# A change to a kernel

A Trainium2 kernel in Tile. Each change is traced through the code before it is run; then its result is given, and at the end why.

## The inputs

From the reference program:

~~~python
D_MODEL = 1024
BATCH = 1
SEQ = 256
DEPTH = 2
CHUNK = 64
Q_BLOCK = 128
RMS_EPS = 1e-6
CONV_WIDTH = 4
MLA_HEADS = 4
MLA_NOPE = 128
MLA_ROPE = 64
MLA_V = 128
MLA_QK_DIM = MLA_NOPE + MLA_ROPE
MLA_Q_RANK = 512
MLA_KV_RANK = 256
MLA_WIDTH = MLA_HEADS * MLA_V
MLA_SCALE = MLA_QK_DIM ** -0.5
ROPE_THETA = 10000.0
LRU_WIDTH = 512
LRU_BLOCKS = 8
LRU_BLOCK = LRU_WIDTH // LRU_BLOCKS
LRU_C = 8.0
GDN_HEADS = 4
GDN_DK = 128
GDN_DV = 128
GDN_WIDTH = GDN_HEADS * GDN_DV
D_MIX = MLA_WIDTH + LRU_WIDTH + GDN_WIDTH
IN_WIDTHS = (MLA_Q_RANK, MLA_KV_RANK, MLA_ROPE, LRU_WIDTH, LRU_WIDTH, GDN_HEADS * GDN_DK, GDN_HEADS * GDN_DK, GDN_WIDTH, GDN_WIDTH, GDN_HEADS, GDN_HEADS)
D_IN = sum(IN_WIDTHS)
D_FF_DENSE = 2816
N_EXPERTS = 8
TOP_K = 2
D_FF_EXPERT = 3584
N_DENSE = (DEPTH + 1) // 2
N_MOE = DEPTH // 2
kernel_name = "hybrid_mla_rglru_gdn_moe_trunk"
~~~

The reference program's inputs, by name, type and shape:

~~~text
x: float32 [1, 256, 1024]
positions: int32 [1, 256]
mix_norm: float32 [2, 1024]
w_in: float32 [2, 1024, 3912]
mla_q_norm: float32 [2, 512]
mla_w_uq: float32 [2, 512, 768]
mla_kv_norm: float32 [2, 256]
mla_w_ukv: float32 [2, 256, 1024]
mla_q_head_norm: float32 [2, 192]
mla_k_head_norm: float32 [2, 192]
mla_out_norm: float32 [2, 512]
lru_conv_w: float32 [2, 4, 512]
lru_conv_b: float32 [2, 512]
lru_w_a: float32 [2, 8, 64, 64]
lru_b_a: float32 [2, 512]
lru_w_x: float32 [2, 8, 64, 64]
lru_b_x: float32 [2, 512]
lru_lambda: float32 [2, 512]
lru_out_norm: float32 [2, 512]
gdn_conv_w: float32 [2, 4, 1536]
gdn_a_log: float32 [2, 4]
gdn_dt_bias: float32 [2, 4]
gdn_out_norm: float32 [2, 128]
w_out: float32 [2, 1536, 1024]
ffn_norm: float32 [2, 1024]
dense_w_gate: float32 [1, 1024, 2816]
dense_w_up: float32 [1, 1024, 2816]
dense_w_down: float32 [1, 2816, 1024]
router_w: float32 [1, 1024, 8]
moe_w_gate: float32 [1, 8, 1024, 3584]
moe_w_up: float32 [1, 8, 1024, 3584]
moe_w_down: float32 [1, 8, 3584, 1024]
~~~

## The kernel

This version passes the check below. Parts that the changes do not touch are left out, as marked.

~~~python
from contextlib import ExitStack
import numpy as np
import concourse.bass as bass
import concourse.tile as tile
from concourse import mybir
F32 = mybir.dt.float32
F32R = mybir.dt.float32r
BF16 = mybir.dt.bfloat16
I32 = mybir.dt.int32
AF = mybir.ActivationFunctionType
ALU = mybir.AluOpType
AX = mybir.AxisListType
PSUM = bass.MemoryType.PSUM
P = 128
D = 1024
S = 256
NT = S // P
KD = D // P
# ... lines 19 to 25 left out
KF = FF // P
NE = 8
FE = 3584
NG = FE // 512
# ... lines 30 to 52 left out
    1: """
        gdn_in! stats stats gdn_in stats! gdn_in gdn_in! gdn_in gdn_in gdn_in! gdn_in! gdn_in gdn_in gdn_in!
        gdn_in gdn_in gdn_in gdn_in gdn_in gdn_in! gdn_in! prm! misc gdn_in lru_in misc gdn gdn gdn! gdn!
        lru_in gdn gdn gdn! gdn! gdn gdn! gdn! gdn lru_in gdn! gdn! gdn! lru_in gdn lru_in! gdn! gdn gdn gdn
        lru_in gdn gdn! lru_in gdn! gdn! gdn! lru_in lru_out lru_out! lru_out lru_in lru_out mla_in! mla_in!
        lru_out lru_out lru_out! mla_in attn! mla_in! mla_in mla_in! mla_qkv mla_in mla_qkv! mla_qkv! mla_in
        mla_in mla_qkv mla_qkv mla_qkv mla_qkv mla_qkv zgate mla_qkv! mla_qkv mla_qkv mla_qkv mla_qkv!
        mla_qkv! mla_qkv mla_qkv attn attn! attn attn! mla_qkv attn! zgate attn attn! zgate attn! attn zgate
        zgate wo1 attn gdn_out! wo1 gdn_out! gdn_out wo1 attn! wo1 wo0 wo0 wo0 wo0 wo2! wo2 wo1 wo2! free
        wo2 wo0 wo2
    """.split(),
}
HL2 = 2
# ... lines 66 to 71 stand in the diff
GROUPS = ((1, 2), (3, 4), (5, 6), (7,))
YB = 6
PRM = [
    ("mixg", 8), ("ffng", 8), ("qng", 4), ("kvng", 2), ("lcw", 16), ("lcb", 4), ("lba", 4), ("lbx", 4),
    ("log", 4), ("gcw", 48), ("gog", 1), ("qhn", 1), ("khn", 1), ("qhr", 64), ("khr", 64), ("alog", 4),
    ("dtb", 4), ("mog", 512), ("wa", 512), ("wx", 512),
]
CST = [
    ("ident", 128), ("tri", 128), ("suf", 128), ("neg", 128), ("lev", 5 * 32), ("id32", 32), ("iota", 128), ("ifreq", 32),
    ("before", 64), ("lam", 8), ("rw", 64),
]
def _offsets(spec):
    o, r = {}, 0
# ... lines 85 to 91 left out
def body(tc, A, out, layers=DEPTH):
    nc = tc.nc
    V, SC, G, SY = nc.vector, nc.scalar, nc.gpsimd, nc.sync
    keep = tc.keep_in_program_order
    pinned = [False]
    class Ordered:
        def _emit(self, f, *a, **k):
            i = f(*a, **k)
            if pinned[0]:
                pinned[0] = False
                keep(i)
            return i
        def matmul(self, *a, **k):
            return self._emit(nc.tensor.matmul, *a, **k)
        def transpose(self, *a, **k):
            return self._emit(nc.tensor.transpose, *a, **k)
    T = Ordered()
    top = ExitStack()
    uid = [0]
    def nm(s):
        uid[0] += 1
        return f"{s}_{uid[0]}"
    def mk(pool, shape, dt, tag):
        return pool.tile(shape, dt, tag=tag, name=nm(tag))
    with top:
# ... lines 117 to 123 left out
        pgd = psum.enter_context(tc.tile_pool(name="pgd", bufs=3, space=PSUM))
        ptp = psum.enter_context(tc.tile_pool(name="ptp", bufs=2, space=PSUM))
        pmm = psum.enter_context(tc.tile_pool(name="pmm", bufs=3, space=PSUM))
        wide = [(pmm, "mm"), (pgd, "gd")]
        def x_split():
            return [mk(xp, [P, KD, S], F32R, x) for x in ("xh", "xl")]
# ... lines 130 to 134 left out
        def load_prm_rest(l):
            keep(SY.dma_start(prm[l][:, NPRM_A:NPRM], A["prm"][l][:, NPRM_A:]))
        def C(name):
            o, w = CST_OFF[name]
            return cst[:, o:o + w]
# ... lines 140 to 142 left out
        xT = mk(rawp, [P, 2048], F32, "raw").rearrange("p (k t) -> p k t", k=KD)
        load_prm(0)
        SY.dma_start(xT[:, :KD // 2], A["xT"][:, :KD // 2])
        posi = mk(cpool, [P, NT], I32, "posi")
        def load_cst():
            keep(SY.dma_start(cst, A["cst"]))
            keep(SY.dma_start(posi, A["pos"]))
# ... lines 150 to 153 left out
        ident = C("ident")
        def warm(pool, tag, n, kept=False):
            ps = mk(pool, [P, 512], F32, tag)
            for _ in range(n):
                i = T.matmul(ps[:, :P], lhsT=ones, rhs=ones, start=True, stop=True)
                if kept:
                    keep(i)
        def rsqrt_into(dst, src, scale, eps):
            n = list(src.shape)
            V.tensor_scalar(dst, src, scale, eps, ALU.mult, ALU.add)
            G.tensor_tensor(out=dst, in0=dst, in1=mhalf[:, 0:1].to_broadcast(n) if len(n) == 2 else
                            mhalf[:, 0:1].unsqueeze(2).to_broadcast(n), op=ALU.pow)
        def softplus_into(dst, x, n):
# ... lines 167 to 169 left out
            SC.activation(e, ax, AF.Exp, scale=-1.0)
# ... lines 171 to 185 left out
        def open_raw2():
            raw2 = top.enter_context(tc.tile_pool(name="raw2", bufs=RAW2))
            hl2.append(top.enter_context(tc.tile_pool(name="hl2", bufs=HL2)))
# ... lines 189 to 191 left out
        hl2, gp, head = [], [], []
        def ht_tile(tag):
            return gp[-1].tile([P, 512], F32R, tag=tag, name=nm(tag), bufs=2)
        def load(src, n=2048, halves=False):
            kind = head.pop(0) if head else "1"
            if kind not in "12":
# ... lines 198 to 201 left out
                else:
                    bufs = [ht_tile(x) for _ in range(2) for x in ("hth", "htl")]
                w = n // len(bufs)
                bufs = [b.bitcast(F32) for b in bufs]
                for q, b in enumerate(bufs):
# ... lines 207 to 212 left out
            if rawi[0] == 1 or halves:
                keep(SY.dma_start(t[:, :n // 2], src[:, :n // 2]))
                if rawi[0] == 1:
                    keep(SY.dma_start(xT[:, KD // 2:], A["xT"][:, KD // 2:]))
# ... lines 217 to 220 left out
        def split(pieces):
# ... lines 222 to 226 left out
            at = 0
            for w in pieces:
                c = slice(at, at + w.shape[1])
                at += w.shape[1]
                SC.activation(h[:, c], w, AF.Copy)
                V.tensor_tensor(out=lo[:, c], in0=w, in1=h[:, c].bitcast(F32), op=ALU.subtract)
            return h[:, :n], lo[:, :n]
        def chunk(src, nk, cols, halves=False):
            parts = []
            for half in early.pop() if early else load(src, nk * cols, halves):
# ... lines 237 to 240 left out
                parts += [(h[:, k], lo[:, k]) for k in range(kn)]
            return parts
# ... lines 243 to 246 left out
        def proj_steps(parts, xh, xl, pool, tag):
            ps = mk(pool, [P, 2, S], F32, tag)
            n = len(parts)
            for k, (h, lo) in enumerate(parts):
# ... lines 251 to 260 left out
        def proj(parts, xh, xl, pool, tag):
            g = proj_steps(parts, xh, xl, pool, tag)
# ... lines 263 to 267 left out
        warm(ptp, "tp", 24)
# ... lines 269 to 272 left out
        def setup():
            V.tensor_scalar_mul(lam_n, C("lam"), -1.0)
# ... lines 275 to 280 left out
            for t in range(NT):
                V.tensor_scalar_mul(ang[:, t], C("ifreq"), posf[:, t:t + 1])
            twopi = 2.0 * np.pi
            c1 = 6.28125
            c2 = float(np.float32(np.round((twopi - c1) * 2.0 ** 22) / 2.0 ** 22))
            c3 = float(np.float32(twopi - c1 - c2))
            magic = 12582912.0
            k = small.tile([P, NT, 32], F32, tag="rk", name="rk", bufs=1)
            V.tensor_scalar(k, ang, float(np.float32(1.0 / twopi)), magic, ALU.mult, ALU.add)
# ... lines 290 to 292 left out
            pi = float(np.nextafter(np.float32(np.pi), np.float32(0)))
            cosa = small.tile([P, NT, 32], F32, tag="cosa", name="cosa", bufs=1)
            V.tensor_scalar_add(cosa, ang, float(np.float32(np.pi / 2)))
            V.tensor_scalar(k, cosa, float(np.float32(np.pi)), -float(np.float32(twopi)), ALU.is_gt, ALU.mult)
# ... lines 297 to 300 left out
        def gain_split(xh, xl, gain):
            for k in range(KD):
                SC.activation(xh[:, k], xT[:, k], AF.Copy, scale=gain[:, k:k + 1])
                V.scalar_tensor_tensor(xl[:, k], xT[:, k], gain[:, k:k + 1], xh[:, k].bitcast(F32),
                                       ALU.mult, ALU.subtract)
# ... lines 306 to 311 left out
        def norm_stats(rbc, rtok, ps_pool, ps_tag):
            sq = mk(rawp, [P, 2048], F32, "raw")
            sqv = sq.rearrange("p (k t) -> p k t", k=KD)
            for k in range(0, KD, 2):
                SC.activation(sqv[:, k:k + 2], xT[:, k:k + 2], AF.Square)
            return token_stats(sqv, KD, 1.0 / D, rtok, rbc, ps_pool, ps_tag)
        def token_stats(sqv, nk, scale, rtok, rbc, ps_pool, ps_tag, to_sbuf=True):
            red = small.tile([P, S], F32, tag="red", name=nm("red"), bufs=1)
            if nk == KD:
# ... lines 321 to 330 left out
            rsqrt_into(rtok, ps[:, 0:NT], scale, EPS)
# ... lines 332 to 335 left out
            for t in range(NT):
                T.matmul(psb[:, t * P:(t + 1) * P], lhsT=rtok[:, t:t + 1].to_broadcast([P, P]), rhs=ident,
# ... lines 338 to 340 left out
            SC.activation(rbc, psb[:, :S], AF.Copy)
            return rbc
        def bc(ap, shape, axis):
            return ap.unsqueeze(axis).to_broadcast(shape)
        def mixer(l):
            with ExitStack() as st:
                st_m = st.enter_context(ExitStack())
                mp = st_m.enter_context(tc.tile_pool(name=f"mix{l}", bufs=1))
                def b2k(shape=None, tag="g2k", dt=F32, bufs=8):
                    return mp.tile(shape or [P, 4, P], dt, tag=tag, name=nm(tag), bufs=bufs)
                def yhl(tag):
                    return mk(yp, [P, 1024], F32R, "y").rearrange("p (k t) -> p k t", k=4)
                def m4k(tag="m4k", dt=F32, shape=None, bufs=9):
                    return mp.tile(shape or [P, 4, S], dt, tag=tag, name=nm(tag), bufs=bufs)
                def on_act(site):
                    return site in ON_ACT[l]
                def copy(site, dst, src, scale=None):
                    if on_act(site):
                        SC.activation(dst, src, AF.Copy, scale=1.0 if scale is None else scale)
                    elif scale is None:
                        V.tensor_copy(dst, src)
                    else:
                        V.tensor_scalar_mul(dst, src, scale)
                def by_head(site, dst, src, factor):
                    if on_act(site):
                        for h in range(HEADS):
                            SC.activation(dst[:, h], src[:, h], AF.Copy, scale=factor[:, h:h + 1])
# ... lines 368 to 382 left out
                def stats():
                    if l == 0:
                        load_cst()
                    yield from norm_stats(rbc, rtok, ptp, "tp")
                def w_in(i):
                    ps = yield from proj_steps(chunk(A["win"][l, i], KD, 256), xh, xl, pmm, "mm")
# ... lines 389 to 391 left out
                def conv4(cb, co, wname, blk0, bias=None):
                    w = R(l, wname)
                    for b in range(2):
                        c0 = (blk0 + b) * 4
                        SC.activation(co[:, b], cb[:, b, 0:S], AF.Identity, scale=w[:, c0:c0 + 1],
# ... lines 397 to 414 left out
                def w_out(part, yh, yl):
                    for half in range(2):
                        parts = chunk(A["wout"][l, 2 * part + half], 4, 512)
# ... lines 418 to 428 left out
                def misc():
                    rawm = mk(rawp, [P, 2048], F32, "raw")
                    SY.dma_start(rawm[:, :KD * 72], A["wmisc"][l])
                    mh, ml = split([rawm[:, :KD * 72]])
                    mh = mh.rearrange("p (k c) -> p k c", k=KD)
# ... lines 434 to 471 left out
                def gdn():
# ... lines 473 to 495 left out
                    for t in range(NT):
                        pg = mk(pgd, [P, HEADS, P], F32, "gd")
# ... lines 498 to 690 left out
                def lru_out():
# ... lines 692 to 701 left out
                    prb = yield from token_stats(ge, 4, 1.0 / 512, rl, True, ptp, "tp", to_sbuf=False)
# ... lines 703 to 705 left out
                def mla_in():
# ... lines 707 to 714 left out
                    def gsplit(src, nk, gname):
                        h = yhl("h")
                        lo = yhl("l")
                        for k in range(nk):
                            gcol_ = R(l, gname)[:, k:k + 1]
                            SC.activation(h[:, k], src[:, k], AF.Copy, scale=gcol_)
                            V.scalar_tensor_tensor(lo[:, k], src[:, k], gcol_, h[:, k].bitcast(F32),
                                                   ALU.mult, ALU.subtract)
# ... lines 723 to 728 left out
                    yield from token_stats(cq, 4, 1.0 / 512, rcq, None, ptp, "tp")
                    SC.activation(ckv[:, 0:2], ckv[:, 0:2], AF.Square)
                    yield from token_stats(ckv[:, 0:2], 2, 1.0 / 256, rkv, None, ptp, "tp")
# ... lines 732 to 735 left out
                def mla_qkv():
# ... lines 737 to 741 left out
                    for j, name in enumerate(("qhr", "khr")):
# ... lines 743 to 751 left out
                    def rope(x, nh, j, t):
# ... lines 753 to 757 left out
                        G.tensor_tensor(out=ro[:, :, 0], in0=m1[:, :, 0:32], in1=m2[:, :, 32:64], op=ALU.subtract)
                        G.tensor_tensor(out=ro[:, :, 1], in0=m1[:, :, 32:64], in1=m2[:, :, 0:32], op=ALU.add)
                        return ro.rearrange("p a b c -> p a (b c)")
                    def to_channels(site, src, n, dst, gain):
                        pt = mk(ptp, [P, n, P], F32, "tp")
                        for h in range(n):
                            T.transpose(pt[:, h], src[:, h * P:(h + 1) * P], ident)
                        copy(site, dst, pt, gain)
                    pb = mk(pgd, [P, NT, HEADS, 64], F32, "gd")
                    turned = []
                    for t in range(NT):
                        tsl = slice(t * P, (t + 1) * P)
# ... lines 770 to 796 left out
                    for t in range(NT):
                        tsl = slice(t * P, (t + 1) * P)
# ... lines 799 to 808 left out
                        s2 = small.tile([P, 64], F32, tag="s2k", name=nm("s2k"), bufs=1)
# ... lines 810 to 822 left out
                        ro = rope(tm[:, t, 0:64].unsqueeze(1), 1, 1, t)
                        kr = b2k([P, HEADS, 64], "rp", bufs=RP)
                        V.tensor_tensor(out=kr, in0=ro.to_broadcast([P, HEADS, 64]), in1=bc(n1, [P, HEADS, 64], 2),
# ... lines 826 to 828 left out
                def attn():
                    nonlocal ah, al
                    sm = m4k()
                    for t in range(NT):
                        nk = (t + 1) * P
                        tsl = slice(t * P, (t + 1) * P)
# ... lines 835 to 852 left out
                        for h in range(HEADS):
                            SC.activation(smv[:, h], smv[:, h], AF.Exp, bias=mx[:, h:h + 1], scale=SCALE,
# ... lines 855 to 857 left out
                        for kt in range(t + 1):
                            yield
                            pt = mk(ptp, [P, HEADS, P], F32, "tp")
                            for h in range(HEADS):
                                T.transpose(pt[:, h], sm[:, h, kt * P:(kt + 1) * P], ident)
                            copy("pT", pT[:, kt], pt)
# ... lines 864 to 881 left out
                        pt = mk(ptp, [P, HEADS, P], F32, "tp")
                        for h in range(HEADS):
                            T.transpose(pt[:, h], of[:, h * P:(h + 1) * P], ident)
                        SC.activation(ah[:, :, tsl], pt, AF.Copy)
                        V.tensor_tensor(out=al[:, :, tsl], in0=pt, in1=ah[:, :, tsl].bitcast(F32), op=ALU.subtract)
                def zgate():
# ... lines 888 to 892 left out
                    SC.activation(zs, zs, AF.Silu)
                def gdn_out():
# ... lines 895 to 897 left out
                    for t in range(NT):
                        tsl = slice(t * P, (t + 1) * P)
                        yield
                        pt = mk(ptp, [P, HEADS, P], F32, "tp")
                        for h in range(HEADS):
                            T.transpose(pt[:, h], gy[t][:, h], ident)
                        yt = b2k()
                        V.scalar_tensor_tensor(yt, pt, R(l, "gog"), zs[:, :, tsl], ALU.mult, ALU.mult)
                        SC.activation(gh[:, :, tsl], yt, AF.Copy)
                        V.tensor_tensor(out=gl[:, :, tsl], in0=yt, in1=gh[:, :, tsl].bitcast(F32), op=ALU.subtract)
# ... lines 908 to 941 left out
        def dense(l):
            with ExitStack() as st:
                fp = st.enter_context(tc.tile_pool(name=f"ffn{l}", bufs=1))
# ... lines 945 to 950 left out
                def gate(f, ps):
                    g1 = fp.tile([P, S], F32, tag="g1", name=nm("g1"), bufs=2)
                    V.tensor_tensor(out=g1, in0=ps[:, 0], in1=rbc, op=ALU.mult)
                    sg = fp.tile([P, S], F32, tag="sg", name=nm("sg"), bufs=2)
                    SC.activation(sg, g1, AF.Silu)
                    G.tensor_tensor(out=sg, in0=sg, in1=rbc, op=ALU.mult)
                    hd = fp.tile([P, S], F32, tag="hd", name=nm("hd"), bufs=2)
                    V.tensor_tensor(out=hd, in0=ps[:, 1], in1=sg, op=ALU.mult)
                    SC.activation(hh[:, f], hd, AF.Copy)
                    V.tensor_tensor(out=hl[:, f], in0=hd, in1=hh[:, f].bitcast(F32), op=ALU.subtract)
                waiting = []
                for f in range(KF):
                    waiting.append((f, proj(chunk(A["dgu"][f], KD, 256), xh, xl, *wide[f % 2])))
                    if f == 0:
                        stats = norm_stats(rbc, rtok, ptp, "tp")
# ... lines 966 to 973 left out
                for dp in range(4):
                    pd = [mk(pool, [P, S], F32, tag) for pool, tag in wide]
                    for k0 in range(0, KF, 8):
                        kn = min(8, KF - k0)
                        parts = chunk(A["ddn"][dp][:, k0 * 256:(k0 + kn) * 256], kn, 256)
                        for b in range(2):
                            for k in range(kn):
                                h, lo = parts[k]
# ... lines 982 to 986 left out
        def moe(l):
            psum.close()
            with ExitStack() as st:
                ep = st.enter_context(tc.tile_pool(name="moe", bufs=1))
                ptp = st.enter_context(tc.tile_pool(name="ptpe", bufs=2, space=PSUM))
                pgu = st.enter_context(tc.tile_pool(name="pgu", bufs=3, space=PSUM))
                pyp = st.enter_context(tc.tile_pool(name="pye", bufs=1, space=PSUM))
                rtok = mk(ep, [P, NT], F32, "ertok")
                acc = mk(ep, [P, NT, D], F32, "acc")
# ... lines 996 to 999 left out
                overi = mk(ep, [P, NE], I32, "overi")
                gain = mk(ep, [P, KD], F32, "gain")
                V.tensor_copy(gain, R(l, "ffng"))
                rwg = mk(ep, [P, KD, NE], F32, "rwg")
                V.tensor_tensor(out=rwg, in0=C("rw").rearrange("p (k e) -> p k e", k=KD), in1=bc(gain, [P, KD, NE], 2),
                                op=ALU.mult)
                idr = mk(ep, [P, P], F32R, "idr")
                V.tensor_copy(idr, ident)
                tri_b = mk(ep, [P, P], BF16, "tri_b")
                ones_b = mk(ep, [P, P], BF16, "ones_b")
                V.tensor_copy(tri_b, C("tri"))
                V.tensor_copy(ones_b, ones)
# ... lines 1012 to 1027 stand in the diff
                    for _, narrow in group:
                        dts = [F32] if narrow else [F32R, F32R]
                        xe.append([mk(yp, [P, 1024], dt, "y").rearrange("p (k c) -> p k c", k=KD) for dt in dts])
                    if first:
                        with tc.issue_after(oh_last.ins):
                            first()
# ... lines 1034 to 1042 stand in the diff
                                                   xe[j][0][:, kk].bitcast(F32), ALU.mult, ALU.subtract)
                    for kp in range(KD // per):
                        pg = mk(*((pyp, [P, per, n, P], F32, f"py{kp}") if first else (ptp, [P, per, n, P], F32, "tp")))
# ... lines 1046 to 1054 stand in the diff
                            evac(kp, pg, j)
                    def rest():
                        pt = mk(ptp, [P, n, S], F32, "tp")
                        for j in range(n):
                            for t in range(NT):
                                T.matmul(pt[:, j, t * P:(t + 1) * P], lhsT=oh[:, t, j], rhs=idr,
                                         start=True, stop=True)
                        SC.activation(ohT, pt, AF.Copy)
                        pr = mk(ptp, [P, n], F32, "tp")
                        for j in range(n):
                            for t in range(NT):
                                T.matmul(pr[:, j:j + 1], lhsT=oh[:, t, j].bitcast(F32), rhs=rtok[:, t:t + 1],
                                         start=t == 0, stop=t == 1)
                        V.tensor_copy(rs, pr)
                    return [(xe[j], ohT[:, j], rs[:, j:j + 1]) for j in range(n)], rest
                plog = mk(ptp, [P, NT, NE], F32, "tp")
                for k in range(KD):
                    for t in range(NT):
                        lg_last = T.matmul(plog[:, t], lhsT=xT[:, k, t * P:(t + 1) * P], rhs=rwg[:, k],
                                           start=k == 0 and t == 0, stop=k == KD - 1, skip_group_check=True)
# ... lines 1075 to 1077 left out
                lj = lg.unsqueeze(2).to_broadcast(sh)
                li = lg.unsqueeze(3).to_broadcast(sh)
# ... lines 1080 to 1083 left out
                V.tensor_tensor(out=eq, in0=lj, in1=li, op=ALU.is_equal)
                V.tensor_tensor(out=gt, in0=lj, in1=li, op=ALU.is_gt)
                V.tensor_tensor(out=eq, in0=eq, in1=C("before").rearrange("p (i j) -> p i j", i=NE)
                                .unsqueeze(1).to_broadcast(sh), op=ALU.mult)
# ... lines 1088 to 1091 left out
                ppos = mk(ptp, [P, NT, NE], F32, "tp")
# ... lines 1093 to 1096 left out
                def by_rows(hf, t):
                    pg = mk(pgu, [P, 512], F32, "gu")
                    for k in range(4):
                        T.transpose(pg[:, k * P:(k + 1) * P], xT[:, 4 * hf + k, t * P:(t + 1) * P], ident)
                    cs = slice(512 * hf, 512 * hf + 512)
                    SC.activation(xth[:, t, cs], pg, AF.Copy)
                    V.tensor_tensor(out=xtl[:, t, cs], in0=pg, in1=xth[:, t, cs].bitcast(F32), op=ALU.subtract)
                    SC.activation(acc[:, t, cs], pg, AF.Copy)
# ... lines 1105 to 1107 left out
                def more_rows():
                    with tc.issue_after(lg_last.ins):
                        for hf, t in ((0, 1), (1, 0), (1, 1)):
                            by_rows(hf, t)
                def late():
                    ssq = mk(ep, [P, NT, 2], F32, "ssq")
                    junk = mk(ep, [P, 512], F32, "junk")
                    for t in range(NT):
                        for hf in range(2):
                            SC.activation(junk, acc[:, t, 512 * hf:512 * hf + 512], AF.Square,
                                          accum_out=ssq[:, t, hf:hf + 1])
                    V.tensor_tensor(out=rtok, in0=ssq[:, :, 0], in1=ssq[:, :, 1], op=ALU.add)
                    rsqrt_into(rtok, rtok, 1.0 / D, EPS)
                    pcnt = mk(ptp, [P, NE], F32, "tp")
# ... lines 1122 to 1127 left out
                    for j in range(2):
                        V.tensor_scalar(pick[j], rank, float(j), None, ALU.is_equal)
# ... lines 1130 to 1132 left out
                    V.tensor_tensor(out=e2, in0=vals[1], in1=vals[0], op=ALU.subtract)
# ... lines 1134 to 1143 left out
                NO = NE - 1
# ... lines 1145 to 1150 left out
                def in_order(dst, src):
                    V.tensor_tensor(out=prod, in0=perm.unsqueeze(1).to_broadcast([P, NT, NO, NO]),
                                    in1=src[:, :, 1:NE].unsqueeze(2).to_broadcast([P, NT, NO, NO]), op=ALU.mult)
                    V.tensor_reduce(out=dst, in_=prod, axis=AX.X, op=ALU.add)
                def by_count(pcnt):
# ... lines 1156 to 1158 left out
                    order = mk(ep, [P, NO], F32, "order")
                    ci = cn[:, 1:NE].unsqueeze(2).to_broadcast(sq)
                    cj = cn[:, 1:NE].unsqueeze(1).to_broadcast(sq)
                    V.tensor_tensor(out=more, in0=ci, in1=cj, op=ALU.is_gt)
                    V.tensor_tensor(out=same, in0=ci, in1=cj, op=ALU.is_equal)
                    V.tensor_tensor(out=same, in0=same, in1=C("before").rearrange("p (i j) -> p i j", i=NE)[:, :NO, :NO],
                                    op=ALU.mult)
                    V.tensor_tensor(out=more, in0=more, in1=same, op=ALU.add)
                    V.tensor_reduce(out=order, in_=more, axis=AX.X, op=ALU.add)
                    V.tensor_scalar_add(order, order, 1.0)
                    iota = C("iota")[:, :NO]
                    V.tensor_tensor(out=perm, in0=order.unsqueeze(1).to_broadcast(sq),
                                    in1=iota.unsqueeze(2).to_broadcast(sq), op=ALU.is_equal)
                    eid = mk(ep, [P, 2, NO], F32, "eid")
                    for dst, src in ((eid[:, 0], iota), (eid[:, 1], cn[:, 1:NE])):
                        V.tensor_tensor(out=more, in0=perm, in1=src.unsqueeze(1).to_broadcast(sq), op=ALU.mult)
                        V.tensor_reduce(out=dst, in_=more, axis=AX.X, op=ALU.add)
# ... lines 1176 to 1197 stand in the diff
                def numbers():
                    _, got = nc.values_load_multi_w_load_instructions(
                        eidi[0:1, :], engines=(mybir.EngineType.SP,), min_val=1, max_val=NE - 1)
                    number.extend(got)
                def experts(again=None, skip=0):
                    chosen = list(range(NE)) if again is None else [again]
                    again = again is not None
                    with ExitStack() as s3:
                        raw_pools[:] = ring2
                        rawi[0] = len(ring2)
                        head[:] = () if again else list(HEAD)
                        hl_pools[:] = [hlp if x == "a" else hl2[0] for x in HLSEQ]
# ... lines 1210 to 1216 stand in the diff
                            for t in range(NT):
                                V.tensor_scalar_add(left[:, t:t + 1], slots[chosen[0]](t), -float(skip))
                            slots[chosen[0]] = lambda t: left[:, t:t + 1]
# ... lines 1220 to 1225 stand in the diff
                                    for hf in range(2):
                                        parts = take()
                                        for k in range(4):
                                            kk = 4 * hf + k
                                            for b in range(2):
                                                T.matmul(ps[HP * b:HP * b + HP, 256 * m:256 * m + 256],
                                                         lhsT=xe[0][:, kk, :HP], rhs=parts[k][:, 256 * b:256 * b + 256],
                                                         start=kk == 0, stop=kk == KD - 1)
                                    if m == 0:
                                        mid()
                                sg = sg[:, :256]
                                keep(SC.activation(sg, ps[:, :256], AF.Silu, scale=rs))
                                keep(V.scalar_tensor_tensor(sg, ps[:, 256:], rs, sg, ALU.mult, ALU.mult))
                                return sg
                            ps = []
                            for m in range(2):
                                ps.append(mk(pgu, [P, 512], F32, "gu"))
                                for hf in range(2):
                                    parts = take()
                                    for k in range(4):
                                        kk = 4 * hf + k
                                        mm3(ps[m], (xe[0][:, kk], xe[1][:, kk]), parts[k], kk == 0, kk == KD - 1)
                                if m == 0:
                                    mid()
                            keep(SC.activation(sg, ps[0], AF.Silu, scale=rs))
                            keep(V.scalar_tensor_tensor(sg, ps[1], rs, sg, ALU.mult, ALU.mult))
# ... lines 1252 to 1262 stand in the diff
                            keep(SC.activation(hth, pt, AF.Copy))
                            keep(V.tensor_tensor(out=htl, in0=pt, in1=hth.bitcast(F32), op=ALU.subtract))
                            return hth, htl
                        def down(i, gi, ht, py, mid=None):
                            for c in range(2):
                                if c and mid:
                                    mid()
                                parts = take()
# ... lines 1271 to 1283 stand in the diff
                            ohT = routed[i][1]
                            narrow = is_narrow(i)
                            gates = place(i)[1]
                            yh = mk(hl2[0], [P, 1024], F32R, "h")
# ... lines 1288 to 1304 stand in the diff
                                        SY.dma_start(out[t * P:(t + 1) * P, cs], acc[:, t, cs])
                        def fetch(group):
                            got, rest = gather([(slots[i], is_narrow(i)) for i in group])
                            rest()
                            return got
                        routed = dict(zip(chosen, fetch(chosen) if again else first0))
                        work = [(i, gi) for i in chosen for gi in range(NG) if is_narrow(i) or again]
                        broad = [(i, gi) for i in chosen for gi in range(NG) if not is_narrow(i) and not again]
                        at = [LEAD + j * (len(work) - LEAD) // len(broad) for j in range(len(broad))]
                        for j in reversed(range(len(broad))):
                            work.insert(at[j], broad[j])
                        coming = {} if again else {min(work.index((i, 0)) for i in g) - 2: g for g in GROUPS}
                        specs = []
                        def weights(name, i, *at):
                            if not i:
                                return A[name][(0, *at)]
# ... lines 1321 to 1327 stand in the diff
                        def fresh(name, i, at, nk, cols):
                            halves = not specs
                            if is_narrow(i):
                                got = []
                                for half in load(weights(name, i, *at), nk * cols, halves):
                                    for t in half:
                                        got += [t[:, c:c + cols] for c in range(0, t.shape[1], cols)]
                                return got
                            return chunk(weights(name, i, *at), nk, cols, halves)
                        def take():
                            while specs and len(ready) <= AHEAD:
                                if not again and taken[0] == LATE:
                                    finish()
                                if not number and ORDER[specs[0][1]] is not None:
                                    with tc.issue_after(loaded[-1].ins):
                                        numbers()
                                ready.append(fresh(*specs.pop(0)))
                                taken[0] += 1
                            return ready.pop(0)
                        last, pys, ht = None, {}, []
                        for n, (i, gi) in enumerate(work + [(None, None)]):
                            cur, ht = ht, []
                            def mid():
                                if last is not None:
                                    cur.extend(turn(last[0], last[2]))
                            if i is not None:
                                if n in coming:
                                    routed.update(zip(coming[n], fetch(coming[n])))
                                sg = gate_up(i, mid)
                            if last is not None:
                                li, lgi = last[:2]
                                if lgi == 0:
                                    pys[li] = [mk(pyp, [P, 512], F32, x)
                                               for x in (("py2",) if is_narrow(li) else ("py0", "py1"))]
                                py = pys[li]
                                down(li, lgi, cur, py, (lambda: ht.extend(turn(i, sg))) if (i, gi) == work[-1] else None)
                                if lgi == NG - 1:
                                    combine(li, py)
                            last = (i, gi, sg)
                number = []
                experts()
                rv = nc.values_load(cnt[0:1, 0:1], min_val=0, max_val=S)
# ... lines 1370 to 1376 stand in the diff
        for l in range(layers):
            mixer(l)
            if l % 2 == 0:
                dense(l)
            else:
                moe(l)
def layout(inp):
    f = {k: np.asarray(v) for k, v in inp.items()}
    c = np.ascontiguousarray
    L = DEPTH
    a = {}
    a["xT"] = c(f["x"][0].T.reshape(KD, P, S).transpose(1, 0, 2))
# ... lines 1389 to 1394 left out
    for l in range(L):
# ... lines 1396 to 1408 left out
        order = [w[:, j, h] for h in range(4) for j in (1, 0)] + [w[:, 2, h] for h in range(4)]
        put("gcw", np.stack(order, 0).transpose(2, 0, 1).reshape(P, 48))
# ... lines 1411 to 1430 left out
    putc("ident", np.eye(P))
# ... lines 1432 to 1438 left out
    putc("iota", row(np.arange(1, P + 1, dtype=np.float32)))
# ... lines 1440 to 1444 left out
    putc("rw", f["router_w"][0].reshape(KD, P, NE).transpose(1, 0, 2).reshape(P, 64))
# ... lines 1446 to 1448 left out
    seg = {n: np.arange(sp[q], sp[q + 1]) for q, n in enumerate(
# ... lines 1450 to 1453 left out
    a["win"] = c(w[:, :, perm].reshape(L, KD, P, 15, 256).transpose(0, 3, 2, 1, 4)).reshape(L, 15, P, 2048)
    misc = np.concatenate([seg[n] for n in ("kr", "ga", "gb")])
    a["wmisc"] = c(w[:, :, misc].reshape(L, KD, P, 72).transpose(0, 2, 1, 3)).reshape(L, P, KD * 72)
# ... lines 1457 to 1462 left out
    gu = np.stack([f["dense_w_gate"][0], f["dense_w_up"][0]], 1).reshape(KD, P, 2, KF, P)
    a["dgu"] = c(gu.transpose(3, 1, 0, 2, 4)).reshape(KF, P, 2048)
    a["ddn"] = c(f["dense_w_down"][0].reshape(KF, P, 4, 256).transpose(2, 1, 0, 3)).reshape(4, P, KF * 256)
    gu = np.stack([f["moe_w_gate"][0], f["moe_w_up"][0]], 0).reshape(2, NE, 2, 4, P, NG, 512)
    a["mgu"] = c(gu.transpose(1, 5, 0, 2, 4, 3, 6)).reshape(NE, NG, 2, 2, P, 2048)
    a["mdn"] = c(f["moe_w_down"][0].reshape(NE, KE // 2, 2, P, D).transpose(0, 1, 3, 2, 4)).reshape(
        NE, KE // 2, P, 2048)
    return a
def kernel(**inputs):
# ... lines 1472 to 1478 left out
    out = nc.dram_tensor("out", (S, D), F32, kind="ExternalOutput").ap()
# ... lines 1480 to 1482 left out
    return r.results[0]["out"].reshape(1, S, D)
~~~

## The check

Each version is built for the chip and then run in the instruction-level simulator with its race detector on. The run must end, and the outputs must be finite and agree with the reference within bounds. A version can fail by a data race, a semaphore race, a deadlock, NaN or inf, wrong values, a read of memory that it has not written, or a refusal by the build. The simulator fills memory that was never written with NaN and refuses most reads of bytes that still belong to an earlier tile. Tile gives a tile its slot at its first write; tiles of one tag take their slots in the order in which the code first writes them, while other ready work may be reordered; a deadlock over slots is found when the kernel is built.

## Change 1, to the kernel above

~~~diff
--- before.py
+++ after.py
@@ -66,6 +66,7 @@
 HL = 3
 LATE = 4
 HP = P // 2
+QP = P // 4
 NARROW = 4
 LEAD = 3
 ORDER = (None, 4, 0, 5, 1, 2, 6, 3)
@@ -1012,16 +1013,18 @@
                 def gather(group, first=None):
                     n = len(group)
                     per = 4 // n
-                    thin = n == 1 and group[0][1]
+                    thin = group[0][1] if n == 1 else 0
                     oh = mk(ep, [P, NT, n, P], F32R, "oh")
                     ohT = ep.tile([P, n, S], F32R, tag="ohT", name=nm("ohT"), bufs=2)
                     rs = ep.tile([P, n], F32, tag="rs", name=nm("rs"), bufs=2)
                     for t in range(NT):
                         for j, (slot, narrow) in enumerate(group):
                             if narrow:
+                                n_copies = P // narrow
                                 oh_last = V.tensor_scalar(
-                                    oh[:, t, j].rearrange("p (a c) -> p a c", a=2),
-                                    C("iota")[:, :HP].unsqueeze(1).to_broadcast([P, 2, HP]), slot(t), None, ALU.is_equal)
+                                    oh[:, t, j].rearrange("p (a c) -> p a c", a=n_copies),
+                                    C("iota")[:, :narrow].unsqueeze(1).to_broadcast([P, n_copies, narrow]),
+                                    slot(t), None, ALU.is_equal)
                             else:
                                 oh_last = V.tensor_scalar(oh[:, t, j], C("iota"), slot(t), None, ALU.is_equal)
                     xe = []
@@ -1034,9 +1037,9 @@
                     def evac(kp, pg, j):
                         for k in range(per):
                             kk = per * kp + k
-                            if group[j][1]:
-                                SC.activation(xe[j][0][:, kk, :HP], pg[:, k, j, :HP], AF.Copy,
-                                                    scale=gain[:, kk:kk + 1])
+                            w = group[j][1]
+                            if w:
+                                SC.activation(xe[j][0][:, kk, :w], pg[:, k, j, :w], AF.Copy, scale=gain[:, kk:kk + 1])
                                 continue
                             SC.activation(xe[j][0][:, kk], pg[:, k, j], AF.Copy, scale=gain[:, kk:kk + 1])
                             V.scalar_tensor_tensor(xe[j][1][:, kk], pg[:, k, j], gain[:, kk:kk + 1],
@@ -1046,9 +1049,9 @@
                         for k in range(per):
                             kk = per * kp + k
                             for q in range(2 * NT):
-                                T.matmul(pg[:, k, 0, :HP] if thin else pg[:, k].rearrange("p a b -> p (a b)"),
+                                T.matmul(pg[:, k, 0, :thin] if thin else pg[:, k].rearrange("p a b -> p (a b)"),
                                          lhsT=(xth, xtl)[q // NT][:, q % NT, kk * P:(kk + 1) * P],
-                                         rhs=oh[:, q % NT, 0, :HP] if thin else
+                                         rhs=oh[:, q % NT, 0, :thin] if thin else
                                          oh[:, q % NT].rearrange("p a b -> p (a b)"),
                                          start=q == 0, stop=q == 2 * NT - 1)
                         for j in range(n):
@@ -1176,22 +1179,23 @@
                     V.tensor_copy(eidi, eid[:, 0])
                     over = mk(ep, [P, NE], F32, "over")
                     V.tensor_scalar_add(over[:, 0:1], cn[:, 0:1], -float(HP))
-                    V.tensor_scalar_add(over[:, 1:1 + NARROW], eid[:, 1, :NARROW], -float(HP))
+                    V.tensor_scalar_add(over[:, 1:2], eid[:, 1, :1], -float(QP))
+                    V.tensor_scalar_add(over[:, 2:1 + NARROW], eid[:, 1, 1:NARROW], -float(HP))
                     V.tensor_scalar_add(over[:, 1 + NARROW:], eid[:, 1, NARROW:], -float(P))
                     V.tensor_scalar_max(over, over, 0.0)
                     V.tensor_copy(overi, over)
                     V.tensor_reduce(out=over[:, 0:1], in_=over, axis=AX.X, op=ALU.max)
                     V.tensor_copy(cnt, over[:, 0:1])
                     in_order(poss, posm)
-                def narrow_rank(i):
-                    return not i or ORDER[i] < NARROW
+                def room(i):
+                    return P if i and ORDER[i] >= NARROW else QP if ORDER[i] == 0 else HP
                 def place(i):
                     if not i:
                         return lambda t: posm[:, t, 0:1], lambda t: comb[:, t, 0:1], None
                     o = ORDER[i]
                     return lambda t: poss[:, t, o:o + 1], lambda t: combs[:, t, o:o + 1], o
                 warm(pyp, "py2", 3, True)
-                first0, rest0 = gather([(place(0)[0], True)], more_rows)
+                first0, rest0 = gather([(place(0)[0], HP)], more_rows)
                 def finish():
                     late()
                     rest0()
@@ -1210,7 +1214,7 @@
                         hli[0] = 0
                         gp.append(s3.enter_context(tc.tile_pool(name=nm("exp"), bufs=1)))
                         def is_narrow(i):
-                            return not again and narrow_rank(i)
+                            return 0 if again or room(i) == P else room(i)
                         slots = [place(i)[0] for i in range(NE)]
                         if again:
                             left = mk(gp[-1], [P, NT], F32, "left")
@@ -1220,6 +1224,22 @@
                         def gate_up(i, mid):
                             xe, _, rs = routed[i]
                             sg = gp[-1].tile([P, 512], F32, tag="esg", name=nm("esg"), bufs=2)
+                            if is_narrow(i) == QP:
+                                ps = mk(pgu, [P, 512], F32, "gu")
+                                for hf in range(2):
+                                    parts = [take(), take()]
+                                    for k in range(4):
+                                        kk = 4 * hf + k
+                                        for q in range(4):
+                                            T.matmul(ps[QP * q:QP * q + QP, :256], lhsT=xe[0][:, kk, :QP],
+                                                     rhs=parts[q // 2][k][:, 256 * (q % 2):256 * (q % 2) + 256],
+                                                     start=kk == 0, stop=kk == KD - 1)
+                                        if kk == 5:
+                                            mid()
+                                sg = sg[HP:, :256]
+                                keep(SC.activation(sg, ps[:HP, :256], AF.Silu, scale=rs[:HP]))
+                                keep(V.scalar_tensor_tensor(sg, ps[HP:, :256], rs[HP:], sg, ALU.mult, ALU.mult))
+                                return sg
                             if is_narrow(i):
                                 ps = mk(pgu, [P, 512], F32, "gu")
                                 for m in range(2):
@@ -1252,11 +1272,12 @@
                             return sg
                         def turn(i, sg):
                             n = 2 if is_narrow(i) else 4
-                            pt = mk(ptp, [P, n, P], F32, "tp")
+                            r = HP if is_narrow(i) == QP else 0
+                            pt = mk(ptp, [P, n, P - r], F32, "tp")
                             for k in range(n):
-                                T.transpose(pt[:, k], sg[:, k * P:(k + 1) * P], ident)
+                                T.transpose(pt[:, k], sg[:, k * P:(k + 1) * P], ident[r:, r:])
                             if is_narrow(i):
-                                ht = gp[-1].tile([P, n, P], F32, tag="hth", name=nm("htn"), bufs=2)
+                                ht = gp[-1].tile([P, n, P - r], F32, tag="hth", name=nm("htn"), bufs=2)
                                 keep(SC.activation(ht, pt, AF.Copy))
                                 return ht,
                             hth, htl = (ht_tile(x).rearrange("p (k c) -> p k c", k=4) for x in ("hth", "htl"))
@@ -1271,13 +1292,16 @@
                                 for k in range(2):
                                     f = 2 * c + k
                                     first, last = gi == 0 and f == 0, gi == NG - 1 and f == 3
-                                    for hf in range(2):
-                                        cs = slice(512 * hf, 512 * hf + 512)
-                                        if is_narrow(i):
-                                            T.matmul(py[0][HP * hf:HP * hf + HP],
-                                                     lhsT=ht[0][:, f % 2, HP * (f // 2):HP * (f // 2) + HP],
-                                                     rhs=parts[k][:, cs], start=first, stop=last)
-                                        else:
+                                    w = is_narrow(i)
+                                    if w:
+                                        cw = 8 * w
+                                        for q in range(P // w):
+                                            T.matmul(py[0][w * q:w * q + w, :cw],
+                                                     lhsT=ht[0][:, f % 2, w * (f // 2):w * (f // 2) + w],
+                                                     rhs=parts[k][:, cw * q:cw * q + cw], start=first, stop=last)
+                                    else:
+                                        for hf in range(2):
+                                            cs = slice(512 * hf, 512 * hf + 512)
                                             h, lo = parts[k]
                                             mm3(py[hf], (ht[0][:, f], ht[1][:, f]), (h[:, cs], lo[:, cs]), first, last)
                         def combine(i, py):
@@ -1288,17 +1312,23 @@
                             yl = mk(hl2[0], [P, 1024], F32R, "l")
                             for hf in range(2):
                                 cs = slice(512 * hf, 512 * hf + 512)
-                                rows = slice(HP * hf, HP * hf + HP) if narrow else slice(0, P)
-                                ys = slice(0, 512) if narrow else cs
+                                if narrow:
+                                    ys = slice(0, 8 * narrow)
+                                    at = [(slice(narrow * q, narrow * q + narrow), ys) for q in range(P // narrow)]
+                                    at = at[hf * len(at) // 2:(hf + 1) * len(at) // 2]
+                                else:
+                                    ys, at = cs, [(slice(0, P), cs)]
                                 if not (narrow and hf):
-                                    SC.activation(yh[:, ys], py[hf], AF.Copy)
-                                    V.tensor_tensor(out=yl[:, ys], in0=py[hf], in1=yh[:, ys].bitcast(F32),
-                                                    op=ALU.subtract)
+                                    pyv = py[hf][:, :ys.stop - ys.start]
+                                    SC.activation(yh[:, ys], pyv, AF.Copy)
+                                    V.tensor_tensor(out=yl[:, ys], in0=pyv, in1=yh[:, ys].bitcast(F32), op=ALU.subtract)
                                 for t in range(NT):
                                     pc = mk(ptp, [P, 512], F32, "tp")
-                                    for q, yy in enumerate((yh, yl)):
-                                        T.matmul(pc, lhsT=ohT[rows, t * P:(t + 1) * P], rhs=yy[rows, ys],
-                                                 start=q == 0, stop=q == 1)
+                                    w = 512 // len(at)
+                                    for a, (rows, ys) in enumerate(at):
+                                        for q, yy in enumerate((yh, yl)):
+                                            T.matmul(pc[:, a * w:a * w + w], lhsT=ohT[rows, t * P:(t + 1) * P],
+                                                     rhs=yy[rows, ys], start=q == 0, stop=q == 1)
                                     V.scalar_tensor_tensor(acc[:, t, cs], pc, gates(t), acc[:, t, cs],
                                                            ALU.mult, ALU.add)
                                     if i == work[-1][0]:
@@ -1321,7 +1351,10 @@
                             return A[name][(bass.ds(number[ORDER[i]], 1), *at)].rearrange("o p c -> (o p) c")
                         for w, before in zip(work + [None], [None] + work):
                             if w:
-                                specs += [("mgu", w[0], (w[1], m, hf), 4, 512) for m in range(2) for hf in range(2)]
+                                order = [(m, hf) for m in range(2) for hf in range(2)]
+                                if is_narrow(w[0]) == QP:
+                                    order = [(m, hf) for hf, m in order]
+                                specs += [("mgu", w[0], (w[1], *mh), 4, 512) for mh in order]
                             if before:
                                 specs += [("mdn", before[0], (2 * before[1] + c,), 2, 1024) for c in range(2)]
                         ready, taken = [], [0]
@@ -1370,7 +1403,7 @@
                 with tc.If(rv > 0):
                     for i in range(NE):
                         j = 1 + ORDER[i] if i else 0
-                        for skip in ((HP, HP + P) if not i else (HP if narrow_rank(i) else P,)):
+                        for skip in ((HP, HP + P) if not i else (room(i),)):
                             r = nc.values_load(overi[0:1, j:j + 1], min_val=0, max_val=S)
                             with tc.If(r > (P if skip > P else 0)):
                                 experts(i, skip)
~~~

### Trace

1. Hunks, in order.
- `QP = P // 4` = 32.
- `gather`: `thin` and `narrow` become widths (0, 32, 64); `oh` holds `P // narrow` copies of the iota compare.
- `evac` and the gather matmul use `:w` / `:thin`.
- `over[:, 1:2]` subtracts 32; columns 2..4 subtract 64.
- `room(i)` replaces `narrow_rank`; `is_narrow` returns a width.
- `gate_up`: new QP branch, one "gu" bank, four quadrant matmuls, `sg[HP:, :256]`.
- `turn`: `pt` and `ht` become [P, 2, 64]; `ident[64:, 64:]`.
- `down`: `P // w` quadrant matmuls into "py2".
- `combine`: several matmul groups per `pc` tile (tag "tp").
- `specs`: "mgu" order swapped for QP.
- Overflow pass: `skip = room(i)`.

2. Who is QP? `ORDER = (None, 4, 0, 5, 1, 2, 6, 3)`. `room(0)`: `i` is 0, `None == 0` is false, so 64. `room(2)` = 32. `room(1)`, `room(3)`, `room(6)` = 128, so `is_narrow` is 0. Experts 4, 5, 7 give 64. Only i = 2 takes the new path. It sits in group (1, 2): n = 2, per = 2, thin = 0.

3. Gather for i = 2. `oh[:, t, 1]` is 4 copies of iota 1..32 compared with the slot, all 128 columns written. `pg[:, k]` is fully written; `evac` copies `:32` into `xe`, and `gate_up` reads `xe[0][:, kk, :QP]`, the same columns. `ohT[:, 1]` and `rs[:, 1]` come from the full `oh`, so row p holds slot p % 32 + 1 in every quadrant. Group (7,) keeps thin = 64. Slots above 32 match nothing and are left to the overflow pass.

4. Overflow. j = 1 + 0 = 1 for i = 2, and `over[:, 1:2]` is count − 32; `skip` = 32, the condition is `r > 0`; `left = slot − 32`. In that pass `is_narrow` is 0, so the old wide path and old spec order hold. Columns 0, 1, 2:5, 5:8 cover all eight of `over`. Consistent.

5. Weight order. `order` = (0,0),(0,1),(1,0),(1,1); unpacked as `hf, m` it yields (m, hf) = (0,0),(1,0),(0,1),(1,1). So `[take(), take()]` is gate then up for hf 0, then for hf 1. `parts[q // 2]`: q 0, 1 gate columns 0:256, 256:512; q 2, 3 up. Four takes per `gate_up`, as before; `mid()` fires once, at kk = 5. Two weight tiles are now live together and `take` prefetches `AHEAD` more. Does the ring run out? `AHEAD`, `RAW2` and `load` are left out, so this stays open.

6. PSUM flags in `gate_up`. Four groups share one bank on partitions 0, 32, 64, 96, each with `start=kk == 0`. The Trainium skill, "PSUM — Partial Sum Buffer", states that a first matmul clears bits only in the quadrants it writes, and that groups in different quadrants of a bank are independent. M = 32 is exactly one quadrant, so no group clears another. All operands start at SBUF partition 0: one row tile, different column tiles.

7. Epilogue. ScalarE reads `ps[:HP, :256]` with `rs[:HP]` and writes `sg[64:128, :256]`. The vector op reads `ps[HP:]` (PSUM), `rs[HP:]` and `sg` (both SBUF, both starting at 64). Row 64 + 32b + s gets silu(gate block b, slot s) × up block b, since `rs` repeats every 32 rows. Every byte read was written. The activation's output starts at 64 while input and scale start at 0; the Trainium skill does not say whether the build accepts that, so it remains a refusal risk.

8. `turn`. `sg` is [64, 256] at partition 64; `ident[64:, 64:]` is a 64 × 64 identity at the same partition. `pt[:, k]` is [128, 64]: column 32b + s, row c is feature 256b + 128k + c. Both transposes use row position 64. `down` reads `ht[0][:, f % 2, 32*(f // 2):+32]`: feature 256(f//2) + 128(f%2) = 128f. Correct for f = 0..3.

9. `down`, w = 32: cw = 256, q = 0..3 writes `py[0][32q:32q+32, :256]` from columns 256q. One group per quadrant, `first` only at gi 0, f 0. For w = 64: cw = 512, q = 0, 1, the old code. `combine` then reads `py[0][:, :256]`, all 128 partitions written.

10. `combine`, wide and 64 cases. Wide: `at` = [(0:128, cs)], w = 512. For 64: `at` has two entries, sliced to one per hf: rows 0:64, then 64:128, w = 512. Each `pc` is written from a single row position. The rebinding of `ys` in the inner loop is reset at the next hf. Unchanged in effect.

11. `combine`, narrow = 32. `at` has four entries; hf 0 keeps rows 0:32 and 32:64, hf 1 keeps 64:96 and 96:128; w = 256. For hf 0, t 0, one tile `pc = mk(ptp, [P, 512], F32, "tp")`, 2 KiB, one bank:
- a 0, q 0, 1: `pc[:, 0:256]`, `lhsT=ohT[0:32]`, `rhs=yy[0:32]`.
- a 1, q 0, 1: `pc[:, 256:512]`, `lhsT=ohT[32:64]`, `rhs=yy[32:64]`.

Values first: the start of a 1 clears the bank's bits after group a 0 has been issued in full, data stays, and column 512hf + 256a matches quadrant 2hf + a. The arithmetic is right if the writes do not overlap.

12. Do they overlap? The Trainium skill, "TensorE: Matmul & The Clock Gate", states that the row tile comes from the operands' start partition and that K = 32 matmuls in distinct row groups run concurrently, starting about 4 ns apart. So a 0, q 1 (row tile 0) and a 1, q 0 (row tile 32) are in flight together, both writing all four quadrants of the same bank. The PSUM page of the Trainium skill states that different row tiles may not access one bank at the same time, that software must synchronise them, and that disjoint columns still collide. What orders them? They are neighbours on TensorE, write disjoint columns of one tile, and Tile gives two TensorE instructions queue order only, which does not suffice across row tiles. `pinned` / `keep` fix program order, not completion. No wait lies between them. This is a PSUM bank conflict, on each of the four `pc` tiles of expert 2, on every schedule.

13. Other row-tile neighbours. Successive `pc` tiles (row 32, then row 0) rotate through two "tp" slots, and a reused slot waits for the vector read of its earlier tile. `pt` in `turn` is reused the same way. Space does not grow: `pt` and `ht` shrink.

14. Weighing. Indices, flags and first writes close (steps 2 to 10). Two possible build-time failures stay open and would come first: a refusal of the partition shift in step 7 or of the row-tile sharing itself, and a slot deadlock in step 5; neither follows from printed lines. The conflict of step 12 is in the unconditional `experts()` call and is certain by the printed lines. The forecast is a data race on `pc`, between the matmuls from rows 0:32 and 32:64.

Verdict before the run: it fails with a data race (chance of passing: 30 in 100).

### Result

The version failed with a data race.

~~~text
PsumBankConflict: PSUM bank conflict (core 0): PE WRITE(tp_1595_10140) and the earlier PE WRITE(tp_1595_10140) both use PSUM bank 1, partitions 0-31, and nothing orders them: the earlier instruction is PE instruction #6265 and engine PE is only synchronized with PE instructions through #6255. PSUM collision: two Tensor Engine matmuls from different row tiles (stationary operands at SBUF partitions 0 and 32, tiling mode 32x128) write the same PSUM bank quadrant (partitions 0-127 and 0-127) without ordering. The PE array runs different row tiles of one tiling mode concurrently; on trn2 this is NRT error 1004 (PSUM_COLLISION) at 4 or more fp32 columns per matmul and silently wrong sums at 1-2 columns.
Prior Instruction I-10142 :  PE Matmult wait:S[DVE_49]>=1005 out=[dt.float32@tp_1595_10140_set:[[512, 128], [1, 256]]] in=[dt.float32r@l_1594_10137_set:[[1024, 32], [1, 256]], dt.float32r@ohT_1117_7769_set+256:[[512, 32], [1, 128]]] start_tensor_calc=False stop_tensor_calc=True tile_size=(32, 128) tile_position=(0, 0) 
Current Instruction I-10143 :  PE Matmult out=[dt.float32@tp_1595_10140_set+256:[[512, 128], [1, 256]]] in=[dt.float32r@h_1593_10136_set+32768:[[1024, 32], [1, 256]], dt.float32r@ohT_1117_7769_set+16640:[[512, 32], [1, 128]]] start_tensor_calc=True stop_tensor_calc=False tile_size=(32, 128) tile_position=(32, 0) 
~~~

## Trying a fix

Steps 11 and 12 found this fault. In `combine` for expert 2, the earlier matmul I-10142 (tile_position (0, 0)) and the current I-10143 (tile_position (32, 0), offset +256) write one `pc`, tp_1595_10140, in bank 1. Each row group needs its own "tp" tile.

~~~diff
--- before.py
+++ after.py
@@ -1324,12 +1324,12 @@
                                     V.tensor_tensor(out=yl[:, ys], in0=pyv, in1=yh[:, ys].bitcast(F32), op=ALU.subtract)
                                 for t in range(NT):
-                                    pc = mk(ptp, [P, 512], F32, "tp")
                                     w = 512 // len(at)
                                     for a, (rows, ys) in enumerate(at):
+                                        pc = mk(ptp, [P, 512], F32, "tp")
                                         for q, yy in enumerate((yh, yl)):
-                                            T.matmul(pc[:, a * w:a * w + w], lhsT=ohT[rows, t * P:(t + 1) * P],
+                                            T.matmul(pc[:, :w], lhsT=ohT[rows, t * P:(t + 1) * P],
                                                      rhs=yy[rows, ys], start=q == 0, stop=q == 1)
-                                    V.scalar_tensor_tensor(acc[:, t, cs], pc, gates(t), acc[:, t, cs],
-                                                           ALU.mult, ALU.add)
+                                        av = acc[:, t, 512 * hf + a * w:512 * hf + a * w + w]
+                                        V.scalar_tensor_tensor(av, pc[:, :w], gates(t), av, ALU.mult, ALU.add)
                                     if i == work[-1][0]:
                                         SY.dma_start(out[t * P:(t + 1) * P, cs], acc[:, t, cs])
~~~

Each `pc` is now written from one row tile. Neighbouring groups use the two "tp" banks, and a third waits for the vector read of the first. Expert 2 takes eight short-lived `pc` tiles instead of four, with no more space; `av` covers the same columns once, before the output DMA. The other experts keep one group per tile. The build of change 1 has passed, so the remaining risk is likely a later race or wrong values in the same path. Chance of passing: 87 in 100.

The patched version passed the check.

The run confirms that one `pc` tile per row group removes the collision and that the values hold; the patched version was not run on a chip. The patch cures the fault. It gives up the packing of two 256-column groups into one tile, so expert 2 makes eight vector updates of `acc` where four stood. No other printed place shows the same sharing.

## Why change 1 failed

The deciding rule comes from the message and from the Trainium skill, "PSUM — Partial Sum Buffer": different row tiles of one tiling mode may not write one bank quadrant at the same time, and software must order them. Before the change each `pc` was written from one `rows` value, which protected these lines. The fault also applies on a chip: that page reports error 1004 at 4 or more fp32 columns per matmul, and these write 256.

The trace in hindsight. Steps 11 and 12 decided it and hold. Step 5 rested on left-out lines (`AHEAD`, `RAW2`, `load`) and step 7 left the partition shift of `sg[HP:, :256]` open. The build accepted the kernel, so neither a slot deadlock nor a refusal occurred, and the patched version passes with those lines kept.

To carry over. When a change packs several matmul groups into one PSUM tile, compare the start partitions of their `lhsT` and `rhs`: groups from different row tiles of one tiling mode that write the same quadrant of one bank need separate PSUM tiles, or a wait or an explicit drain between them, even at disjoint columns.
